# A change to a kernel

A Trainium2 kernel in raw Bass for eight cores. Each change is traced through the code before it is run; then its result is given, and at the end why.

## The inputs

From the reference program:

~~~python
D_MODEL = 2048
BATCH = 4
SEQ = 2048
DEPTH = 2
DEC_BATCH = 32
DEC_SEQ = 1
PAST_LEN = 16384
MIX_WIDTH = D_MODEL
ATTN_WIDTH = MIX_WIDTH // 2
GM_WIDTH = MIX_WIDTH - ATTN_WIDTH
HEAD_DIM = 64
N_HEADS = ATTN_WIDTH // HEAD_DIM
N_KV_HEADS = N_HEADS // 4
GQA_GROUP = N_HEADS // N_KV_HEADS
WINDOW = 128
ROPE_THETA = 10000.0
CHUNK = 128
GM_HEADS = 8
GM_HD = GM_WIDTH // GM_HEADS
D_FF = 11 * D_MODEL // 4
CONV_W = 3
KV_WIDTH = N_KV_HEADS * HEAD_DIM
IN_COLS = ATTN_WIDTH + 2 * KV_WIDTH + 2 * GM_WIDTH
EPS = 1e-6
NEG = -1e30
def setup_inputs(seed: int = 0) -> dict:
    key = jax.random.key(seed)
    ks = jax.random.split(key, 24)
    nrm = lambda k, shape, s: jax.random.normal(k, shape, dtype=jnp.float32) * s
    D = D_MODEL
    return {
        "x_prompt": nrm(ks[0], (BATCH, SEQ, D), 1.0),
        "x_sample": nrm(ks[1], (DEC_BATCH, DEC_SEQ, D), 1.0),
        "cache_k": nrm(ks[2], (DEPTH, DEC_BATCH, WINDOW, N_KV_HEADS, HEAD_DIM), 1.0),
        "cache_v": nrm(ks[3], (DEPTH, DEC_BATCH, WINDOW, N_KV_HEADS, HEAD_DIM), 1.0),
        "state_conv": nrm(ks[4], (DEPTH, DEC_BATCH, CONV_W - 1, D_FF), 1.0),
        "c_prompt": nrm(ks[5], (BATCH, D), 1.0),
        "c_sample": nrm(ks[6], (DEC_BATCH, D), 1.0),
        "w_ada": nrm(ks[7], (DEPTH, D, 6 * D), 0.3 * D ** -0.5),
        "b_ada": nrm(ks[8], (DEPTH, 6 * D), 0.02),
        "g_norm1": 1.0 + nrm(ks[9], (DEPTH, D), 0.02),
        "g_norm2": 1.0 + nrm(ks[10], (DEPTH, D), 0.02),
        "w_in": nrm(ks[11], (DEPTH, D, IN_COLS), D ** -0.5),
        "gm_gain": 1.0 + nrm(ks[12], (DEPTH, GM_WIDTH), 0.02),
        "gm_ws": nrm(ks[13], (DEPTH, GM_HEADS, CHUNK, CHUNK), CHUNK ** -0.5),
        "gm_bs": 1.0 + nrm(ks[14], (DEPTH, GM_HEADS, CHUNK), 0.02),
        "sinks": nrm(ks[15], (DEPTH, N_HEADS), 1.0),
        "w_out": nrm(ks[16], (DEPTH, MIX_WIDTH, D), MIX_WIDTH ** -0.5),
        "w_gate": nrm(ks[17], (DEPTH, D, D_FF), D ** -0.5),
        "w_up": nrm(ks[18], (DEPTH, D, D_FF), D ** -0.5),
        "conv_w": nrm(ks[19], (DEPTH, CONV_W, D_FF), CONV_W ** -0.5),
        "conv_b": nrm(ks[20], (DEPTH, D_FF), 0.02),
        "w_down": nrm(ks[21], (DEPTH, D_FF, D), D_FF ** -0.5),
        "g_final": 1.0 + nrm(ks[22], (D,), 0.02),
    }
~~~

## The kernel

This version passes the check below. Parts that the changes do not touch are left out, as marked.

~~~python
import contextlib
import numpy as np
import concourse.bass as bass
import concourse.mybir as mybir
from concourse.bass_utils import run_bass_kernel_spmd
F32 = mybir.dt.float32
BF16 = mybir.dt.bfloat16
AF = mybir.ActivationFunctionType
ALU = mybir.AluOpType
AX = mybir.AxisListType
D = 2048
NCH = 16
DFF = 5632
NFF = 44
SG = 4
C0 = 124
X0 = 252
PC = 1408
HW = PC - C0 + SG
XW = PC - X0 + SG
# ... lines 21 to 27 left out
ROW = XW * 4
LAYER = [dict(kb=1, qb=2, o0=252, n0=252, f0=254, cut=[252, 640, 1026, 1412], fcut=[254, 640, 1026, 1412]),
         dict(kb=2, qb=3, o0=382, n0=382, f0=384, cut=[382, 727, 1070, 1412], fcut=[384, 727, 1070, 1412])]
def pairs(cut):
    return list(zip(cut[:-1], cut[1:]))
TABLE = [("cT", 80), ("b", 192), ("g", 80), ("cw", 264), ("cb", 88), ("sk", 32), ("skr", 4), ("w00", 16), ("flag", 1),
         ("cos", 13 * 32), ("sin", 13 * 32), ("nsin", 13 * 32)]
TAB = {}
_o = 0
for _n, _w in TABLE:
    TAB[_n] = (_o, _w)
    _o += _w
TABW = _o
TABLE_B = [("ident", 128), ("ones", 128), ("mean", 128), ("mask", 512), ("smask", 136), ("tri", 128), ("bs", 256)]
TABB = {}
_o = 0
for _n, _w in TABLE_B:
    TABB[_n] = (_o, _w)
# ... lines 46 to 52 stand in the diff
        nq, ng = 12 - LAYER[l]["qb"], 12 - LAYER[l]["kb"]
        out += [("kv", l, 0)]
        for t in range(2 * nq + 4):
            if t in (0, nq):
# ... lines 57 to 63 stand in the diff
            if l == 0 and t in ADA_STEPS:
                out += [("ada", 0, 16 + ADA_STEPS.index(t))]
        out += [("u", l, 1), ("u", l, 2)]
        out += [("ada", 0, j) for j in (32, 33)] if l == 0 else []
        out += [("u", l, 3)]
        out += [("ada", 0, j) for j in (34, 35)] if l == 0 else []
        for j in range(4):
            out += [("oa", l, j)]
            out += [("ada", 0, 36 + j)] if l == 0 else []
        out += [("og", l, j) for j in range(4)]
        for fc in range(NFF):
            out += [("gu", l, fc)]
            if 4 <= fc < NFF - 4 and fc % 2 == 0:
                out += [("dn", l, fc // 4 - 1, (fc % 4) // 2)]
            out += [("ada", l, j) for j in ada_late(fc)]
            if l == 0:
                out += [("ada", 1, j) for j in ada_beside(fc)]
# ... lines 81 to 90 left out
SLABS = slab_list()
SLAB = {k: s for s, k in enumerate(SLABS)}
class Counts:
# ... lines 94 to 96 left out
    def sem(self, name):
        if name not in self.handle:
            self.handle[name] = self.es.enter_context(self.nc.semaphore(name))
            self.n[name] = 0
        return self.handle[name]
    def up(self, name, key=None, by=1):
        sem = self.sem(name)
        self.n[name] += by
        self.now[name, key] = self.n[name]
        return sem, by
    def at(self, name, key=None):
        sem = self.sem(name)
        return sem, (self.noted[name, key] if self.noted is not None else 1)
def slab_homes(noted):
    home, before, when = [], [], {}
    inside = [None] * (NS + 2 * FAR)
    for s, key in enumerate(SLABS):
        l, homes = int(s >= SLAB["kv", 1, 0]), range(NS)
# ... lines 115 to 120 left out
        if SLAB["gu", l, 0] <= s < SLAB["dn", l, 9, 0]:
            homes = range(NS + FAR)
        elif SLAB["kv", l, 0] <= s < SLAB["u", l, 0]:
            homes = list(range(NS)) + [NS + FAR, NS + FAR + 1]
        if noted is None:
            q = s % NS
        else:
            q = min(homes, key=lambda i: -1 if inside[i] is None else noted["order", when.get(inside[i], inside[i])])
        home.append(q)
        before.append(inside[q])
        inside[q] = s
    return home, before
def emit(nc, es, noted):
    def din(name, shape):
        return nc.dram_tensor(name, list(shape), F32, kind="ExternalInput").ap()
    def dout(name, shape):
        return nc.dram_tensor(name, list(shape), F32, kind="ExternalOutput").ap()
    w_all = din("w_all", [len(SLABS), 128, 4096])
    x0_d = din("x0", [128, NCH, X0 - C0])
    x_d = din("x", [128, NCH, XW])
# ... lines 141 to 158 left out
    x_keep = nc.dram_tensor("x_keep", [128, NCH, XW], F32, kind="Internal").ap()
    T = Counts(nc, es, noted)
    up, at = T.up, T.at
    pe, act, dve, pool, sp = nc.tensor, nc.scalar, nc.vector, nc.gpsimd, nc.sync
    def sb(name, shape, dt=F32):
        return es.enter_context(nc.sbuf_tensor(name, list(shape), dt))
    x_at = -(-nc.sbuf_base // 32) * 32
    xT = sb("xT", [128, NCH, XW])
# ... lines 167 to 178 left out
    def place(name, off, shape, dt=F32):
        return nc.alloc_sbuf_tensor_at(name, list(shape), dt, offset=stage0 + off)
    ring += [place("far%d" % i, 22432 + 8192 * i, [128, 4096], BF16) for i in range(FAR)]
    def place_away(name, off, shape, dt=F32):
        size = int(np.prod(shape[1:])) * (4 if dt == F32 else 2)
        assert off + size <= NCH * ROW, off + size
        return nc.alloc_sbuf_tensor_at(name, list(shape), dt, offset=x_at + off)
    ring += [place_away("away%d" % i, 8192 * i, [128, 4096], BF16) for i in range(FAR)]
    def tab(name, a=0, b=None):
        o, w = TAB[name]
        return table[:, o + a:o + (w if b is None else b)]
    def tabb(name, a=0, b=None):
        o, w = TABB[name]
        return tableb[:, o + a:o + (w if b is None else b)]
# ... lines 193 to 198 left out
    at_bank = {}
    def nxt():
        b = turn[0]
        turn[0] = (b + 1) % around[0]
        return b
    home, before = slab_homes(noted)
    nth = [1 + home[:s].count(home[s]) for s in range(len(SLABS))]
    finished = [0]
    def done(s, name, key):
        T.now["order", s] = finished[0]
        T.now["done", s] = (name, key)
        finished[0] += 1
    def pool_slab(s):
        if before[s] in [("far", 0), ("far", 1)]:
            nm = (before[s][1], 1)
# ... lines 214 to 220 stand in the diff
                pool.wait_ge(*at(part))
        elif before[s] is not None:
            pool.wait_ge(*(at(*noted["done", before[s]]) if noted is not None else at("ada_mm", 0)))
        pool.dma_start(out=ring[home[s]][:, :], in_=w_all[s]).then_inc(T.sem("slab%d_in" % home[s]), 16)
    def all_kept(engine):
        for part in ("x_kept0", "x_kept1", "x_kept2"):
            engine.wait_ge(*at(part))
        engine.wait_ge(*at("x_kept3", 3))
    def pe_slab(s):
        pe.wait_ge(T.sem("slab%d_in" % home[s]), 16 * nth[s])
    def slab(s, k):
        return ring[home[s]][:, :].rearrange("p (k n) -> p k n", k=k)
    hc = lambda g: g - C0
    xc = lambda g: g - X0
    def pe_ada(l, j):
        s = SLAB["ada", l, j]
        b = nxt()
        at_bank["ada", l, j] = b
        pe_slab(s)
        pe.wait_ge(*at(*busy[b]))
        v = slab(s, 16)
# ... lines 242 to 248 left out
    def dve_ada(l, j):
        b = at_bank["ada", l, j]
# ... lines 251 to 254 left out
                          op=ALU.add).then_inc(*up("ada_add", (l, j)))
    def dve_gain(l, pi):
        off = 16 if pi == 0 else 64
        for j in range(0, 16) if pi == 0 else range(24, 40):
            dve.wait_ge(*at("ada_add", (l, j)))
        dve.scalar_tensor_tensor(out=A5[:, 2 * l + pi, :, :], in0=modT[:, l, off:off + 16, :], scalar=1.0,
                                 in1=tab("g", (2 * pi + l) * 16, (2 * pi + l) * 16 + 16).unsqueeze(2).to_broadcast(
                                     [128, 16, 5]), op0=ALU.add, op1=ALU.mult).then_inc(*up("gain5", (l, pi)))
    NO = REGION - 24960
    sq = [place("sq%d" % i, NO + 3136 * i, [128, 4, 392], BF16) for i in range(2)]
    tn = [place("tn%d" % i, NO + 6272 + 6208 * i, [128, 4, 388]) for i in range(2)]
    rs = [place("rs%d" % i, NO + 18688 + 1568 * i, [128, 392]) for i in range(4)]
    x0 = place("x0", 0, [128, NCH, 128])
    TILES = {(0, 0): [(C0, X0)] + pairs(LAYER[0]["cut"]), (0, 1): pairs(LAYER[0]["cut"]), (1, 0): pairs(LAYER[0]["cut"]),
             (1, 1): pairs(LAYER[1]["cut"]), (2, 0): pairs(LAYER[1]["fcut"])}
# ... lines 270 to 276 stand in the diff
    def x_cols(nm, n, c4):
        a, b = TILES[nm][n]
        if a < X0:
            return x0[:, 4 * c4:4 * c4 + 4, :]
        return xT[:, 4 * c4:4 * c4 + 4, xc(a):xc(b)]
    def norm_act_square(nm, n, c4, ready):
        a, b = TILES[nm][n]
        for name, key in ready:
            act.wait_ge(*at(name, key))
        old = prior(nm, n, 2 - c4)
        if old:
            act.wait_ge(*at("nrm_mm", old))
        act.activation(out=sq[c4 % 2][:, :, 0:b - a], in_=x_cols(nm, n, c4), func=AF.Square).then_inc(
            *up("nrm_sq", (nm, n, c4)))
    def norm_pe_mean(nm, n, c4):
        a, b = TILES[nm][n]
        if c4 == 0:
            at_bank["nrm", nm, n] = 7
            pe.wait_ge(*at(*busy[7]))
        pe.wait_ge(*at("nrm_sq", (nm, n, c4)))
        for j in range(4):
            ins = pe.matmul(bank[7][:, 0:b - a], mean, sq[c4 % 2][:, j, 0:b - a], start=(c4 == 0 and j == 0),
                            stop=(c4 == 3 and j == 3))
        ins.then_inc(*up("nrm_mm", (nm, n, c4)))
        busy[7] = ("nrm_sqrt", (nm, n))
    def norm_act_root(nm, n):
        a, b = TILES[nm][n]
        act.wait_ge(*at("nrm_mm", (nm, n, 3)))
        act.activation(out=rs[n][:, 0:b - a], in_=bank[at_bank["nrm", nm, n]][:, 0:b - a], func=AF.Sqrt,
                       bias=eps[:, 0:1]).then_inc(*up("nrm_sqrt", (nm, n)))
    def norm_dve_root(nm, n):
        a, b = TILES[nm][n]
        dve.wait_ge(*at("nrm_sqrt", (nm, n)))
        dve.reciprocal(out=rs[n][:, 0:b - a], in_=rs[n][:, 0:b - a]).then_inc(*up("nrm_rs", (nm, n)))
    def norm_dve_step(nm, n, c4, h_free):
        l, pi = nm
        a, b = TILES[nm][n]
        w, last = b - a, b == PC + SG
        sh = 0 if pi == 0 else 48
        p = w - SG if last else w
        if c4 == 0:
            dve.wait_ge(*at("nrm_rs", (nm, n)))
            dve.wait_ge(*at(*h_free))
# ... lines 320 to 326 stand in the diff
                          op=ALU.mult).then_inc(*up("nrm_t", (nm, n, c4)))
        if last:
            dve.wait_ge(*at("nrm_t", (nm, n, c4)))
            ch = 4 * c4 + 3
            dve.tensor_scalar(out=hT[:, ch, hc(a):hc(a) + p], in0=t[:, 3, 0:p], scalar1=A5[:, 2 * l + pi, ch, 0:1],
                              scalar2=modT[:, l, sh + ch, 0:1], op0=ALU.mult, op1=ALU.add)
            dve.tensor_tensor(out=t[:, :, p:w], in0=t[:, :, p:w], in1=A5[:, 2 * l + pi, 4 * c4:4 * c4 + 4, 1:5],
                              op=ALU.mult).then_inc(*up("nrm_ts", (nm, c4)))
            dve.wait_ge(*at("nrm_ts", (nm, c4)))
            dve.tensor_tensor(out=hT[:, 4 * c4:4 * c4 + 4, hc(PC):hc(PC) + SG], in0=t[:, :, p:w],
                              in1=modT[:, l, sh + 4 * c4:sh + 4 * c4 + 4, 1:5], op=ALU.add).then_inc(
                *up("h_dve", (nm, n, c4)))
    def norm_dve_flag(nm):
        dve.wait_ge(*at("h_act", (nm, 0, 3)))
        dve.tensor_scalar(out=hT[:, :, hc(382):hc(384)], in0=hT[:, :, hc(382):hc(384)], scalar1=tab("flag"),
                          scalar2=None, op0=ALU.mult).then_inc(*up("h_flag", nm))
    def norm_act_step(nm, n, c4, h_free):
        l, pi = nm
        a, b = TILES[nm][n]
        last = b == PC + SG
# ... lines 347 to 353 stand in the diff
            ch = 4 * c4 + j
            ins = act.activation(out=hT[:, ch, hc(a):hc(a) + p], in_=tn[c4 % 2][:, j, 0:p], func=AF.Identity,
                                 bias=modT[:, l, sh + ch, 0:1], scale=A5[:, 2 * l + pi, ch, 0:1])
        ins.then_inc(*up("h_act", (nm, n, c4)))
    def beside_pe(nm, k):
        if k:
            norm_pe_mean(nm, (k - 1) // 4, (k - 1) % 4)
    def beside_act(nm, k, ready, step):
        n, j = divmod(k, 4)
        if k < 12:
            norm_act_square(nm, n, j, ready)
        if n and j == 0:
            norm_act_root(nm, n - 1)
        if n == 3:
            for c4 in range(4):
# ... lines 369 to 372 left out
    def beside_dve(nm, k, step):
        n, j = divmod(k, 4)
        if n == 3:
            norm_dve_root(nm, 2)
            for c4 in range(4):
                step(2, c4)
        elif n and j:
            if j == 1:
                norm_dve_root(nm, n - 1)
            for c4 in ((0,), (1, 2), (3,))[j - 1]:
                step(n - 1, c4)
        elif n == 2 and nm[1] == 1:
            norm_dve_flag(nm)
    def pe_h(nm, n):
        pe.wait_ge(*at("h_act", (nm, n, 3)))
        if nm == (0, 0) or n == len(TILES[nm]) - 1:
            pe.wait_ge(*at("h_dve", (nm, n, 3)))
        if nm[1] == 1 and n == 0:
            pe.wait_ge(*at("h_flag", nm))
    def tile_of(nm, g):
# ... lines 393 to 407 stand in the diff
            if n == 0:
                act.wait_ge(*at("x_in%d" % c4))
            if i >= 2:
                act.wait_ge(*at("nrm_mm", (nm, turns[i - 2][1], turns[i - 2][0])))
            act.activation(out=sq[i % 2][:, :, 0:b - a], in_=x_cols(nm, n, c4), func=AF.Square).then_inc(
                *up("nrm_sq", (nm, n, c4)))
        def pe_mean(i):
            c4, n = turns[i]
            a, b = TILES[nm][n]
            q = 4 + n
            pe.wait_ge(*at("nrm_sq", (nm, n, c4)))
            for j in range(4):
                ins = pe.matmul(bank[q][:, 0:b - a], mean, sq[i % 2][:, j, 0:b - a], start=(c4 == 0 and j == 0),
                                stop=(c4 == 3 and j == 3))
            ins.then_inc(*up("nrm_mm", (nm, n, c4)))
            at_bank["nrm", nm, n] = q
            busy[q] = ("nrm_sqrt", (nm, n))
        def dve_pair(k):
            ch, last = 2 * k, k == 7
            dve.wait_ge(*at("ada_add", (0, k)))
            dve.scalar_tensor_tensor(out=A5[:, 0, ch:ch + 2, :], in0=modT[:, 0, 16 + ch:18 + ch, :], scalar=1.0,
                                     in1=tab("g", ch, ch + 2).unsqueeze(2).to_broadcast([128, 2, 5]), op0=ALU.add,
                                     op1=ALU.mult).then_inc(*up("gain2", k))
            for n in range(nt):
                a, b = TILES[nm][n]
                w, end = b - a, b == PC + SG
                p = w - SG if end else w
                i = nt * k + n
# ... lines 436 to 439 left out
                src = x0[:, ch:ch + 2, :] if a < X0 else xT[:, ch:ch + 2, xc(a):xc(b)]
                if k == 0:
                    dve.wait_ge(*at("nrm_rs", (nm, n)))
                dve.tensor_tensor(out=t[:, 0:2, 0:w], in0=src, in1=rs[n][:, 0:w].unsqueeze(1).to_broadcast([128, 2, w]),
                                  op=ALU.mult).then_inc(*up("nrm_t", (nm, n, k)))
                dve.wait_ge(*at("nrm_t", (nm, n, k)))
                if n == 0:
                    dve.wait_ge(*at("gain2", k))
                ins = dve.tensor_scalar(out=hT[:, ch + 1, hc(a):hc(a) + p], in0=t[:, 1, 0:p], scalar1=A5[:, 0, ch + 1, 0:1],
                                        scalar2=modT[:, 0, ch + 1, 0:1], op0=ALU.mult, op1=ALU.add)
                if end:
# ... lines 451 to 453 left out
                    ins = dve.tensor_tensor(out=hT[:, ch:ch + 2, hc(PC):hc(PC) + SG], in0=t[:, 0:2, p:w],
                                            in1=modT[:, 0, ch:ch + 2, 1:5], op=ALU.add)
                ins.then_inc(*up("h_dve", mark(i)))
        def act_pair(k):
            ch = 2 * k
            act.wait_ge(*at("gain2", k))
            for n in range(nt):
                a, b = TILES[nm][n]
                p = b - a - SG if b == PC + SG else b - a
                i = nt * k + n
                act.wait_ge(*at("nrm_t", (nm, n, k)))
                act.activation(out=hT[:, ch, hc(a):hc(a) + p], in_=tn[i % 2][:, 0, 0:p], func=AF.Identity,
                               bias=modT[:, 0, ch, 0:1], scale=A5[:, 0, ch, 0:1]).then_inc(*up("h_act", mark(i)))
        def mark(i):
            k, n = divmod(i, nt)
            return (nm, n, 3) if k == 7 else (nm, n, ("pair", k))
        def pe_side():
# ... lines 471 to 473 left out
            for k, j in enumerate(FIRST):
                pe_ada(0, j)
                if k < 4:
                    for n in range(nt):
                        pe_mean(nt * k + n)
            around[0] = 8
        def act_side():
# ... lines 481 to 484 left out
            for i in range(4 * nt):
                act_square(i)
            for n in range(nt):
                norm_act_root(nm, n)
            for k in range(8):
                act_pair(k)
        def dve_side():
# ... lines 492 to 497 left out
            for j in FIRST[:FREE]:
                dve_ada(0, j)
            for n in range(nt):
                norm_dve_root(nm, n)
            for k in range(8):
                for j in FIRST[max(2 * k, FREE):2 * k + 2]:
                    dve_ada(0, j)
                dve_pair(k)
        def pool_side():
            pool.dma_start(out=tableb[:, :], in_=tableb_d).then_inc(*up("tableb_in", None, 16))
            for j in FIRST:
                pool_slab(SLAB["ada", 0, j])
# ... lines 510 to 512 left out
    def mixing_memory(l):
        kb0 = LAYER[l]["kb"]
        groups = list(range(kb0, 11)) + ["s"]
        NG = len(groups)
        WX = PC + SG - LAYER[l]["o0"]
# ... lines 518 to 544 left out
    def pe_gate_unit(l, h, ti):
        s = SLAB["u", l, h // 2]
        a, z = pairs(LAYER[l]["cut"])[ti]
        if h % 2 == 0 and ti == 0:
            pe_slab(s)
        v = slab(s, 16)
# ... lines 551 to 559 left out
    def act_gate_unit(l, h, ti, A):
        a, z = pairs(LAYER[l]["cut"])[ti]
# ... lines 562 to 565 left out
    def attention(l):
        nm = (l, 0)
# ... lines 568 to 571 left out
        kvs = list(range(kb0, 11)) + ["small"]
        qs = list(range(qb0, 11)) + ["small"]
        nq = len(qs)
        WX = PC + SG - o0
# ... lines 576 to 593 left out
        hsq = mem("hsq", [128, NCH, 8], BF16)
        Qz = mem("Qz", [64, 2, 160], BF16)
        Qe = mem("Qe", [64, 2, 32], BF16)
        Ps = mem("Ps", [64, 136], BF16)
        PTs = mem("PTs", [128, 64], BF16)
        PTx = mem("PTx", [8, 64], BF16)
        st = [mem("st%d" % i, [128, 7, 4]) for i in range(3)]
        qb = [mem("qb%d" % i, [128, 512], BF16) for i in range(2)]
        qT = mem("qT", [128, 4, 128], BF16)
        spare = mem("spare", [128, 2])
        kf, ks_, vf, vs_ = [mem("st_" + c, [128, 128]) for c in ("kf", "ks", "vf", "vs")]
        assert offs[0] <= ACTA, offs[0]
        actA = place("actA_%d" % l, ACTA, [128, 8, WX], BF16)
        ac = lambda g: g - o0
        steps = 2 * nq + 4
# ... lines 609 to 615 stand in the diff
            return (p, n - 1) if n else (p - 1, nq - 2) if p else None
        def rope_index(kind, b):
            if b != "small":
                return b - 1
            return 10 + l + (1 if kind == "q" else 0)
        def rows(b):
            return 8 if b == "small" else 128
        def kb_last(n):
            return max(k for k in range(len(kvs)) if k % KB == n % KB)
        def pe_kv(p, n):
            s = SLAB["kv", l, p]
            b = kvs[n]
            R = rows(b)
            q = nxt()
            at_bank["kv", p, n] = q
            if p == 0 and b != "small":
                pe_h(nm, tile_of(nm, 128 * b + 128))
            pe.wait_ge(*at(*busy[q]))
            v = slab(s, 16)
            if p == 0 and b == "small":
                pe.wait_ge(*at("h_small", l))
            cols = (lambda c: hsk[:, c, :]) if b == "small" else (lambda c: hT[:, c, hc(128 * b):hc(128 * b + 128)])
            for c in range(NCH):
                ins = pe.matmul(bank[q][0:R, 0:256], cols(c), v[:, c, :], start=(c == 0), stop=(c == NCH - 1))
            ins.then_inc(*up("kv_mm", (l, p, n)))
            done(s, "kv_mm", (l, p, n))
            busy[q] = ("v_copy", (l, p, n))
        def pe_ktr(p, n):
            b = kvs[n]
            R = rows(b)
            q = nxt()
            at_bank["ktr", p, n] = q
            pe.wait_ge(*at("k_rope", (l, p, n)))
            pe.wait_ge(*at(*busy[q]))
            for i in range(2):
                for par in range(2):
                    ins = pe.transpose(out=bankb[q][64 * par:64 * par + 64, i * 128:i * 128 + R],
                                       in_=kb[n % KB][0:R, i * 64:(i + 1) * 64], identity=ident[0:R, 0:R])
            ins.then_inc(*up("k_tr", (l, p, n)))
            busy[q] = ("k_T", (l, p, n))
        def pe_q(p, n):
# ... lines 657 to 662 left out
            for half in range(2):
                s = SLAB["q", l, p, half]
                if n == 0:
                    pe_slab(s)
                v = slab(s, 8)
# ... lines 668 to 694 left out
        def pe_scores(p, n):
            pe.wait_ge(*at("q_Ts" if qs[n] == "small" else "q_T", (l, p, n)))
            if qs[n] == "small":
                q = nxt()
                at_bank["s", p, n, 0] = q
                pe.wait_ge(*at("k_T", (l, p, len(kvs) - 1)))
                pe.wait_ge(*at("v_copy", (l, p, len(kvs) - 1)))
# ... lines 702 to 783 left out
        def pe_gv(ps, n):
# ... lines 785 to 789 left out
            g0 = hc(PC) if b == "s" else hc(128 * b)
            for half in range(2):
                s = SLAB["gv", l, ps, half]
                if n == 0:
                    pe_slab(s)
                v = slab(s, 8)
# ... lines 796 to 799 left out
                    done(s, "gv_mm", (l, ps, n))
            ins.then_inc(*up("gv_mm", (l, ps, n)))
            busy[q] = ("gv_gelu", (l, ps, n))
        def pe_side():
            around[0], turn[0] = 6, 0
            pe_slab(SLAB["kv", l, 0])
            early = 2 if l else 0
            if early:
                for t in range(6):
                    pe_kv(0, t)
                for t in range(early):
                    pe_q(0, t)
                for t in range(len(kvs)):
                    pe_ktr(0, t)
# ... lines 814 to 822 stand in the diff
                if inside(t - 2):
                    pe_qtr(*pn(t - 2))
                if early <= t and inside(t):
                    pe_q(*pn(t))
                if gv_at(t):
# ... lines 828 to 839 stand in the diff
                    pe_ptr(*pn(t - 3))
                if ada_at(t):
                    pe_ada(0, ada_at(t))
                if inside(t - 2):
                    pe_scores(*pn(t - 2))
            around[0] = 8
        def act_table(func):
            k = 0 if func == AF.Exp else 1
            act.activation(out=spare[:, k:k + 1], in_=eps[:, 0:1], func=func)
        def act_exp(p, n):
            if qs[n] == "small":
                q = at_bank["s", p, n, 0]
                s = st[2]
                act.wait_ge(*at("nm", (l, p, n, 1)))
                if p:
# ... lines 855 to 898 left out
        def act_o(p, n):
# ... lines 900 to 903 left out
            if b == "small":
# ... lines 905 to 907 left out
                act.activation(out=actA[:, 4 * p:4 * p + 4, ac(PC):ac(PC) + SG], in_=src[:, :, 4:8],
# ... lines 909 to 912 left out
        def act_kv(p, n):
            b = kvs[n]
            R = rows(b)
            q = at_bank["kv", p, n]
            act.wait_ge(*at("k_rope", (l, p, n)))
            dst = Vsm[p][0:8, :] if b == "small" else V[p][:, b - kb0, :]
            if l and p and n == 0:
                all_kept(act)
            if b in (10, "small"):
                f = vf if b == 10 else vs_
                if p:
                    act.wait_ge(*at("kv_out", (l, 0)))
                act.activation(out=f[0:R, :], in_=bank[q][0:R, 128:256], func=AF.Copy).then_inc(*up("v_f32", (l, p, n)))
            act.activation(out=dst, in_=bank[q][0:R, 128:256], func=AF.Copy).then_inc(*up("v_copy", (l, p, n)))
        def act_kT(p, n):
            b = kvs[n]
            R = rows(b)
            q = at_bank["ktr", p, n]
            act.wait_ge(*at("k_tr", (l, p, n)))
            dst = ksm[p][:, :, :] if b == "small" else KT[p][:, :, (b - kb0) * 128:(b - kb0 + 1) * 128]
            act.activation(out=dst, in_=bankb[q][:, 0:256].rearrange("p (i n) -> p i n", i=2)[:, :, 0:R],
                           func=AF.Copy).then_inc(*up("k_T", (l, p, n)))
        def act_gelu(ps, n):
            R = SG if M["groups"][n] == "s" else 128
            act.wait_ge(*at("gv_mm", (l, ps, n)))
            if l and n == ps == 0:
                all_kept(act)
            src = bank[at_bank["gv", ps, n]][0:R, :]
            if M["groups"][n] not in (10, "s"):
                src = src.rearrange("p (h c) -> p h c", h=4)
            act.activation(out=M["gelu"](ps, n), in_=src, func=AF.Gelu_apprx_tanh).then_inc(*up("gv_gelu", (l, ps, n)))
# ... lines 944 to 955 stand in the diff
                    act_qT(*pn(t - 2))
                if inside(t - 3):
                    act_exp(*pn(t - 3))
                    if gv_at(t) or u_at(t):
                        act_table(AF.Gelu_apprx_tanh)
                if gv_at(t):
# ... lines 962 to 971 stand in the diff
                    act_pT(*pn(t - 3))
        last_rope = []
        def dve_rope(key, src, dst, nh, R, ri):
            if last_rope:
                dve.wait_ge(*at(*last_rope[-1]))
            x = src.rearrange("p (h a f) -> p h a f", h=nh, a=2)
            cb = tab("cos", ri * 32, ri * 32 + 32)[0:R, :].unsqueeze(1).to_broadcast([R, 2 * nh, 32])
            sn = tab("sin", ri * 32, ri * 32 + 32)[0:R, :].unsqueeze(1).to_broadcast([R, nh, 32])
            ns = tab("nsin", ri * 32, ri * 32 + 32)[0:R, :].unsqueeze(1).to_broadcast([R, nh, 32])
            a = ta[0:R, 0:64 * nh]
            b = tb[0:R, 0:64 * nh].rearrange("p (h a f) -> p h a f", h=nh, a=2)
            dve.tensor_tensor(out=a.rearrange("p (g f) -> p g f", f=32), in0=src.rearrange("p (g f) -> p g f", f=32),
                              in1=cb, op=ALU.mult)
            dve.tensor_tensor(out=b[:, :, 0, :], in0=x[:, :, 1, :], in1=ns, op=ALU.mult)
            dve.tensor_tensor(out=b[:, :, 1, :], in0=x[:, :, 0, :], in1=sn, op=ALU.mult).then_inc(*up("rope_t", key))
            dve.wait_ge(*at("rope_t", key))
            return dve.tensor_tensor(out=dst, in0=a, in1=tb[0:R, 0:64 * nh], op=ALU.add)
        def dve_small_h():
            dve.wait_ge(*at("h_act", (nm, len(TILES[nm]) - 1, 3)))
            dve.wait_ge(*at("h_dve", (nm, len(TILES[nm]) - 1, 3)))
            for dst, g in ((hsk, 128 * kb0 - 4), (hsq, qh)):
                dve.tensor_copy(out=dst[:, :, 0:4], in_=hT[:, :, hc(g):hc(g) + 4])
                ins = dve.tensor_copy(out=dst[:, :, 4:8], in_=hT[:, :, hc(PC):hc(PC) + SG])
            ins.then_inc(*up("h_small", l))
        def dve_k(p, n):
            b = kvs[n]
            R = rows(b)
            q = at_bank["kv", p, n]
            dve.wait_ge(*at("kv_mm", (l, p, n)))
            if n >= KB:
                dve.wait_ge(*at("k_tr", (l, p, n - KB)))
            elif p:
                dve.wait_ge(*at("k_tr", (l, p - 1, kb_last(n))))
            dst = kb[n % KB][0:R, :]
            if b in (10, "small"):
                f = kf if b == 10 else ks_
                if p:
                    dve.wait_ge(*at("kv_out", (l, p - 1)))
                dve_rope((l, "k", p, n), bank[q][0:R, 0:128], f[0:R, :], 2, R, rope_index("k", b)).then_inc(
                    *up("k_f32", (l, p, n)))
                dve.wait_ge(*at("k_f32", (l, p, n)))
                dve.tensor_copy(out=dst, in_=f[0:R, :]).then_inc(*up("k_rope", (l, p, n)))
            else:
                dve_rope((l, "k", p, n), bank[q][0:R, 0:128], dst, 2, R, rope_index("k", b)).then_inc(
                    *up("k_rope", (l, p, n)))
            last_rope.append(("k_rope", (l, p, n)))
# ... lines 1018 to 1104 left out
            b = M["groups"][n]
            R = SG if b == "s" else 128
            g = M["gelu"](ps, n)
            flat = b in (10, "s")
            dve.wait_ge(*at("gv_gelu", (l, ps, n)))
            if n == ps == 0:
                dve.memset(M["ssq"][:, :, :], 0.0).then_inc(*up("gv_zero", l))
                dve.wait_ge(*at("gv_zero", l))
            else:
                dve.wait_ge(*at("gv_ssq", (l, ps, n - 1) if n else (l, ps - 1, NG - 1)))
            o = M["junk"][0:R, :] if flat else M["junk"][0:R, :].rearrange("p (h c) -> p h c", h=4)
            dve.scalar_tensor_tensor(out=o, in0=g, scalar=1.0, in1=g, op0=ALU.mult, op1=ALU.mult,
                                     accum_out=M["ssq"][0:R, n, ps:ps + 1]).then_inc(*up("gv_ssq", (l, ps, n)))
        def dve_side():
# ... lines 1119 to 1129 stand in the diff
                        dve_pnorm(*pn(t - 3), 0)
                if gv_at(t - 1):
                    dve_gv(*gv_at(t - 1))
                if inside(t - 3):
# ... lines 1134 to 1141 stand in the diff
                    dve_pT(*pn(t - 3))
                if ada_at(t):
                    dve_ada(0, ada_at(t))
            if gv_at(steps - 1):
                dve_gv(*gv_at(steps - 1))
        def pool_caches(p):
            if p:
                pool.wait_ge(*at("pv_mm", (l, p - 1, nq - 1)))
            elif l:
                pool.wait_ge(*at("down_mm", (0, 10, 15, 2)))
                pool.wait_ge(*at("keep_out", 0))
            pool.dma_start(out=cK[:, :, :].rearrange("p k n -> p (k n)"), in_=ckT_d[l, p]).then_inc(
                *up("cache_in", (l, p, 0), 16))
            pool.dma_start(out=cV[:, :, :].rearrange("p k n -> p (k n)"), in_=cv_d[l, p]).then_inc(
                *up("cache_in", (l, p), 16))
        def pool_side():
            for key in SLABS[SLAB["kv", l, 0]:SLAB["u", l, 0]]:
                pool_slab(SLAB[key])
                if key in [("gv", l, 0, 1), ("gv", l, 1, 1)]:
                    pool_caches(key[2])
        def sp_side():
# ... lines 1163 to 1166 left out
            for p in range(2):
                n10, nsm = len(kvs) - 2, len(kvs) - 1
# ... lines 1169 to 1179 left out
    def dve_into_x(l, gate, m, b, a, z, wait, mark):
        w = z - a
        p = w - SG if z == PC + SG else w
        dve.wait_ge(*at(*wait))
        ins = dve.scalar_tensor_tensor(out=xT[:, m, xc(a):xc(a) + p], in0=bank[b][:, 0:p],
                                       scalar=modT[:, l, gate + m, 0:1], in1=xT[:, m, xc(a):xc(a) + p], op0=ALU.mult,
                                       op1=ALU.add)
        if z == PC + SG:
            ins = dve.tensor_copy(out=sacc[:, m, :], in_=bank[b][:, p:w])
        ins.then_inc(*up(*mark))
    def dve_samples(l, gate, wait, key, m0=0, m1=NCH):
# ... lines 1191 to 1194 left out
        dve.tensor_tensor(out=xT[:, m0:m1, xc(PC):xc(PC) + SG], in0=xT[:, m0:m1, xc(PC):xc(PC) + SG],
                          in1=sacc[:, m0:m1, :], op=ALU.add).then_inc(*up("x_s2", key))
    def pe_out(l, kind, act_of, order, tiles, extra):
        seen = []
        o0 = LAYER[l]["o0"]
        for n, (j, ti) in enumerate(order):
            s = SLAB[kind, l, j]
# ... lines 1202 to 1205 left out
            v = slab(s, 8)
# ... lines 1207 to 1218 left out
    def gated_mlp(l, nm2, actA, nq, M):
# ... lines 1220 to 1223 left out
        WX = PC + SG - o0
        ac = lambda g: g - o0
        tiles = pairs(L["cut"])
# ... lines 1227 to 1231 left out
        banks_s = [list(range(qb0, qb0 + 4)), list(range(qb0 + 4, qb0 + 8)), list(range(qb0 + 8, 11))]
# ... lines 1233 to 1289 left out
        def act_side():
# ... lines 1291 to 1303 left out
            for k in range(13):
                ready = [("x_s2", (l, "og", k - 8))] if k >= 8 else [("out_add", (l, "og", 4 * (k % 4) + 3, k // 4))]
                beside_act(nm2, k, ready, lambda n, c4: norm_act_step(nm2, n, c4, ("u_mm", (l, 7, 2))))
        def dve_gate(h):
            for x, blocks in enumerate(banks_s):
# ... lines 1309 to 1314 left out
                if x == 2:
                    dve.tensor_tensor(out=A[h][:, 0:nh], in0=bank[q][:, 256:256 + nh], in1=A[h][:, 0:nh], op=ALU.mult)
                    ins = dve.tensor_tensor(out=A[h][:, ac(PC):ac(PC) + SG], in0=bank[q][:, 264:264 + SG],
                                            in1=A[h][:, ac(PC):ac(PC) + SG], op=ALU.mult)
                ins.then_inc(*up("sg_gate", (l, h, x)))
        def dve_side():
# ... lines 1321 to 1326 left out
            for n in [NG - 1, NG - 2] + list(range(NG - 2)):
# ... lines 1328 to 1366 left out
            for k in range(13):
# ... lines 1368 to 1373 left out
                beside_dve(nm2, k, lambda n, c4: norm_dve_step(nm2, n, c4, ("u_mm", (l, 7, 2))))
        def pool_side():
            for key in SLABS[SLAB["u", l, 0]:SLAB["gu", l, 0]]:
                pool_slab(SLAB[key])
        def sp_side():
            def come_back(k):
                m, end = back[k], back[k + 1]
                src = x_keep[:, m:end, xc(o0):XW] if l else x_d[:, m:end, :]
                sp.dma_start(out=xT[:, m:end, xc(o0):XW] if l else xT[:, m:end, :], in_=src).then_inc(
# ... lines 1383 to 1398 left out
    def channel_mlp(l, nm2, nm_next):
# ... lines 1400 to 1403 left out
        WF = PC + SG - f0
# ... lines 1405 to 1424 left out
        def pe_down(g, m, ti):
            s = SLAB["dn", l, g, m // 8]
# ... lines 1427 to 1432 left out
            v = slab(s, 4)
# ... lines 1434 to 1440 left out
        def pe_last(m, ti):
# ... lines 1442 to 1445 left out
            for g in (9, 10):
                s = SLAB["dn", l, g, m // 8]
# ... lines 1448 to 1451 left out
                v = slab(s, 4)
# ... lines 1453 to 1459 left out
        def pe_gate(fc, ti):
            a, z = tiles[ti]
            v = slab(SLAB["gu", l, fc], 32)
# ... lines 1463 to 1472 left out
        def pe_up(fc, ti):
            a, z = tiles[ti]
            v = slab(SLAB["gu", l, fc], 32)
# ... lines 1476 to 1483 left out
            done(SLAB["gu", l, fc], "up_mm", (l, fc, ti))
        def pe_side():
            for part in turns:
                fc = part[0][0]
                dn = downs(fc)
                if part[0][1] == 0:
                    pe_slab(SLAB["gu", l, fc])
# ... lines 1491 to 1512 left out
        def act_tap0(fc, ti):
# ... lines 1514 to 1519 left out
            old = c_before(fc, ti)
            if old:
                act.wait_ge(*at("glu", old))
# ... lines 1523 to 1530 left out
        def act_side():
# ... lines 1532 to 1537 left out
            for k in range(13):
                ready = [("x_s2", (l, "dn", 10, k - 8))] if k >= 8 else [("down_add", (l, 10, 4 * (k % 4) + 3, k // 4))]
                beside_act(nm_next, k, ready, final_act if nm_next[0] == 2 else
                           lambda n, c4: norm_act_step(nm_next, n, c4, ("up_mm", (l, NFF - 1, 2))))
# ... lines 1542 to 1567 left out
        def dve_side():
# ... lines 1569 to 1605 left out
            for k in range(13):
# ... lines 1607 to 1611 left out
                beside_dve(nm_next, k, final_dve if nm_next[0] == 2 else
                           lambda n, c4: norm_dve_step(nm_next, n, c4, ("up_mm", (l, NFF - 1, 2))))
        AT_ONCE = (2, 3)
        def final_dve(n, c4):
# ... lines 1616 to 1618 left out
            if n == 2 and c4 in AT_ONCE:
                for ch in range(4 * c4, 4 * c4 + 4):
                    v = xT[:, ch, xc(a):xc(z)]
# ... lines 1622 to 1625 left out
            v = xT[:, 4 * c4:4 * c4 + 4, xc(a):xc(z)]
            dve.tensor_tensor(out=v, in0=v, in1=rs[n][:, 0:z - a].unsqueeze(1).to_broadcast([128, 4, z - a]),
                              op=ALU.mult).then_inc(*up("fin_t", (n, c4)))
        def final_act(n, c4):
# ... lines 1630 to 1633 left out
            for j in range(4):
                ch = 4 * c4 + j
                v = xT[:, ch, xc(a):xc(z)]
                ins = act.activation(out=v, in_=v, func=AF.Copy, scale=tab("g", 64 + ch, 65 + ch))
            ins.then_inc(*up("fin_y", (n, c4)))
        def pool_side():
            for key in SLABS[SLAB["gu", l, 0]:SLAB["dn", l, 10, 1] + 1]:
                pool_slab(SLAB[key])
        def sp_side():
# ... lines 1643 to 1653 left out
            if l == 1:
                for n, (a, z) in enumerate(tiles):
                    for c4 in range(4):
                        sp.wait_ge(*(at("fin_z", c4) if n == 2 and c4 in AT_ONCE else at("fin_y", (n, c4))))
                        sp.dma_start(out=y_o[:, 4 * c4:4 * c4 + 4, a - f0:z - f0],
                                     in_=xT[:, 4 * c4:4 * c4 + 4, xc(a):xc(z)]).then_inc(*up("y_out", (n, c4), 16))
# ... lines 1660 to 1663 left out
            else:
                for ti, (a, z) in enumerate(tiles[:2]):
                    a = max(a, LAYER[1]["o0"])
                    sp.wait_ge(*at("down_add", (l, 10, 15, ti)))
                    sp.dma_start(out=x_keep[:, :, xc(a):xc(z)], in_=xT[:, :, xc(a):xc(z)]).then_inc(
                        *up("x_kept%d" % ti, None, 16))
                a, z = tiles[2]
                for c4 in range(4):
                    sp.wait_ge(*at("x_s2", (l, "dn", 10, c4)))
                    sp.dma_start(out=x_keep[:, 4 * c4:4 * c4 + 4, xc(a):xc(z)],
                                 in_=xT[:, 4 * c4:4 * c4 + 4, xc(a):xc(z)]).then_inc(
# ... lines 1675 to 1681 left out
    return T.now
# ... lines 1683 to 1696 left out
def _cols(a):
    return np.ascontiguousarray(a.reshape(-1, 128).T)
def _slab(key, w):
    kind, l = key[0], key[1]
    if kind == "ada":
# ... lines 1702 to 1722 left out
def kernel(**inputs):
# ... lines 1724 to 1816 left out
    res = run_bass_kernel_spmd(_NC_CACHE["nc"], in_maps, core_ids=list(range(8)))
# ... lines 1818 to 1845 left out
~~~

## The check

Each version is built for the chip and then run in the instruction-level simulator with its race detector on. The run must end, and the outputs must be finite and agree with the reference within bounds. A version can fail by a data race, a semaphore race, a deadlock, NaN or inf, wrong values, a read of memory that it has not written, or a refusal by the build. The simulator fills memory that was never written with NaN and refuses most reads of bytes that still belong to an earlier tile. The race detector takes semaphore waits and drains, with what follows from them, as order. Queue order serves between TensorE's matmuls and transposes, except in the row-tile case below; on another engine it does not order a compute instruction's write after an earlier compute instruction's read, whatever the distance. It also counts as data races, when nothing orders them, two engines on one PSUM bank and 32-partition quadrant, reads included; two matmuls from different row tiles of one tiling mode into one bank and quadrant; and two Pool instructions in which different Q7 cores both read or both write the same 16 partitions, the cores being counted from each operand's start partition. A wait on an engine's compute instruction covers its earlier compute instructions. Most reads of SBUF or PSUM bytes last written under another tensor's name are refused, padding included.

## Change 1, to the kernel above

~~~diff
--- before.py
+++ after.py
@@ -46,7 +46,7 @@
     _o += _w
 TABBW = _o
 FIRST = [j + k for j in range(8) for k in (8, 0)]
-ADA_STEPS = list(range(2, 9)) + list(range(15, 24))
+ADA_STEPS = list(range(4, 11)) + list(range(15, 24))
 def slab_list():
     out = [("ada", 0, j) for j in FIRST]
     for l in range(2):
@@ -57,7 +57,7 @@
                 out += [("q", l, t // nq, half) for half in range(2)]
             if t in (2, 2 + ng):
                 out += [("gv", l, (t - 2) // ng, half) for half in range(2)]
-            if t == 1:
+            if t == (1 if l else 4):
                 out += [("kv", l, 1)]
             if t == 2 * nq + 1:
                 out += [("u", l, 0)]
@@ -214,7 +214,7 @@
             pool.wait_ge(*at("h_act", (nm, 2, 3)))
             pool.wait_ge(*at("h_dve", (nm, 2, 3)))
         elif before[s] == ("away", 0):
-            pool.wait_ge(*at("nrm_t", ((0, 0), 3, 7)))
+            pool.wait_ge(*at("nrm_t", ((0, 0), 3, 3)))
         elif before[s] == ("away", 1):
             pool.wait_ge(*at("nrm_t", ((1, 0), 2, 0)))
             for part in ("x_kept0", "x_kept1", "x_kept2"):
@@ -270,7 +270,7 @@
     norm_seq = [(0, 0), (0, 1), (1, 0), (1, 1), (2, 0)]
     def prior(nm, n, k):
         i = norm_seq.index(nm)
-        steps = [(norm_seq[0], t, 3) for t in range(len(TILES[norm_seq[0]]))]
+        steps = [(norm_seq[0], t, 3) for t in range(3)] + [(norm_seq[0], 3, c) for c in range(4)]
         steps += [(m, t, c) for m in norm_seq[1:i + 1] for t in range(len(TILES[m])) for c in range(4)]
         j = steps.index((nm, n, 0)) - k
         return steps[j] if j >= 0 else None
@@ -320,7 +320,7 @@
         old = prior(nm, n, 2 - c4)
         if old:
             dve.wait_ge(*at("h_act", old))
-            if TILES[old[0]][old[1]][1] == PC + SG:
+            if old[0] == (0, 0) or TILES[old[0]][old[1]][1] == PC + SG:
                 dve.wait_ge(*at("h_dve", old))
         t = tn[c4 % 2]
         dve.tensor_tensor(out=t[:, :, 0:w], in0=x_cols(nm, n, c4), in1=rs[n][:, 0:w].unsqueeze(1).to_broadcast([128, 4, w]),
@@ -347,7 +347,7 @@
         p = b - a - SG if last else b - a
         sh = 0 if pi == 0 else 48
         if c4 == 0:
-            act.wait_ge(*at("gain5", (l, pi)))
+            act.wait_ge(*(at("gain2", 7) if nm == (0, 0) else at("gain5", (l, pi))))
             act.wait_ge(*at(*h_free))
         act.wait_ge(*at("nrm_t", (nm, n, c4)))
         for j in range(3 if last else 4):
@@ -393,15 +393,21 @@
         return [n for n, (a, b) in enumerate(TILES[nm]) if a < g <= b][0]
     def prologue():
         nm = (0, 0)
-        nt = len(TILES[nm])
+        nt = len(TILES[nm]) - 1
         FREE = 6
+        cut = xc(TILES[nm][nt][0])
         turns = [(c4, n) for c4 in range(4) for n in range(nt)]
         def sp_side():
             sp.dma_start(out=table[:, :], in_=table_d).then_inc(*up("table_in", None, 16))
             sp.dma_start(out=x0[:, :, :], in_=x0_d).then_inc(*up("x0_in", None, 16))
             for c4 in range(4):
-                sp.dma_start(out=xT[:, 4 * c4:4 * c4 + 4, :], in_=x_d[:, 4 * c4:4 * c4 + 4, :]).then_inc(
+                sp.dma_start(out=xT[:, 4 * c4:4 * c4 + 4, 0:cut], in_=x_d[:, 4 * c4:4 * c4 + 4, 0:cut]).then_inc(
                     *up("x_in%d" % c4, None, 16))
+            s = SLAB["ada", 0, FIRST[-1]]
+            sp.wait_ge(T.sem("slab%d_in" % home[s]), 16 * nth[s])
+            for c4 in range(4):
+                sp.dma_start(out=xT[:, 4 * c4:4 * c4 + 4, cut:XW], in_=x_d[:, 4 * c4:4 * c4 + 4, cut:XW]).then_inc(
+                    *up("x_end_in%d" % c4, None, 16))
         def act_square(i):
             c4, n = turns[i]
             a, b = TILES[nm][n]
@@ -609,7 +615,9 @@
         pn = lambda g: divmod(g, nq)
         inside = lambda g: 0 <= g < 2 * nq
         gv_at = lambda t: divmod(t - 2, NG) if 0 <= t - 2 < 2 * NG else None
-        kv_at = lambda t: t - 1 if 0 <= t - 1 < len(kvs) else None
+        ahead = len(kvs) if l else 7
+        later = [(0, n) for n in range(ahead, len(kvs))] + [(1, n) for n in range(len(kvs))]
+        kv_at = lambda t: later[t - 2 + l] if 0 <= t - 2 + l < len(later) else None
         u_at = lambda t: [divmod(2 * (t - 2 * nq - 1) + k, 3) for k in range(2)] if t > 2 * nq else []
         ada_at = lambda t: 16 + ADA_STEPS.index(t) if l == 0 and t in ADA_STEPS else None
         def before(p, n):
@@ -814,9 +822,11 @@
                     if t in (1, 3, 5, 6):
                         pe_kv(0, {1: 6, 3: 7, 5: 8, 6: 9}[t])
             else:
-                for t in range(len(kvs) + 1):
-                    if t < len(kvs):
+                for t in range(ahead + 1):
+                    if t < ahead:
                         pe_kv(0, t)
+                    if 1 <= t < 5:
+                        norm_pe_mean(nm, 3, t - 1)
                     if t >= 1:
                         pe_ktr(0, t - 1)
             for t in range(steps):
@@ -828,12 +838,12 @@
                     pe_gv(*gv_at(t))
                 if inside(t - 4):
                     pe_values(*pn(t - 4))
-                if kv_at(t) is not None:
-                    if t == 1:
+                if kv_at(t):
+                    if kv_at(t) == (1, 0):
                         pe_slab(SLAB["kv", l, 1])
-                    pe_kv(1, kv_at(t))
-                if kv_at(t - 1) is not None:
-                    pe_ktr(1, kv_at(t - 1))
+                    pe_kv(*kv_at(t))
+                if kv_at(t - 1):
+                    pe_ktr(*kv_at(t - 1))
                 for unit in u_at(t):
                     pe_gate_unit(l, *unit)
                 if inside(t - 3):
@@ -944,12 +954,19 @@
         def act_side():
             if l:
                 act.wait_ge(*at("keep_out", 0))
-            for t in range(len(kvs) + 1):
-                if t < len(kvs):
+            for t in range(ahead + 1):
+                if t < ahead:
                     act_kv(0, t)
+                if l == 0 and 1 <= t < 5:
+                    norm_act_square(nm, 3, t - 1, [("x_end_in%d" % (t - 1), None)])
+                if l == 0 and t == 5:
+                    norm_act_root(nm, 3)
                 if t >= 1:
                     act_kT(0, t - 1)
             for t in range(steps):
+                if l == 0 and t < 2:
+                    for c4 in ((0, 1), (2, 3))[t]:
+                        norm_act_step(nm, 3, c4, ("gain2", 7))
                 if inside(t - 3):
                     act_table(AF.Exp)
                 if inside(t - 2):
@@ -962,10 +979,10 @@
                     act_gelu(*gv_at(t))
                 if inside(t - 4):
                     act_o(*pn(t - 4))
-                if kv_at(t) is not None:
-                    act_kv(1, kv_at(t))
-                if kv_at(t - 1) is not None:
-                    act_kT(1, kv_at(t - 1))
+                if kv_at(t):
+                    act_kv(*kv_at(t))
+                if kv_at(t - 1):
+                    act_kT(*kv_at(t - 1))
                 for unit in u_at(t):
                     act_gate_unit(l, *unit, M["A"])
                 if inside(t - 3):
@@ -1119,11 +1136,18 @@
             if l:
                 dve.wait_ge(*at("keep_out", 0))
             dve.memset(Qz[:, :, :], 0.0).then_inc(*up("Qz_zero", l))
-            for t in range(len(kvs)):
-                if t == len(kvs) - (4 if l else 1):
+            for t in range(ahead):
+                if l and t == len(kvs) - 4:
                     dve_small_h()
                 dve_k(0, t)
+                if l == 0 and t == 4:
+                    norm_dve_root(nm, 3)
             for t in range(steps):
+                if l == 0 and t < 2:
+                    for c4 in ((0, 1), (2, 3))[t]:
+                        norm_dve_step(nm, 3, c4, ("gain2", 7))
+                if l == 0 and t == 2:
+                    dve_small_h()
                 if inside(t - 3):
                     dve_max(*pn(t - 3))
                     if qs[pn(t - 3)[1]] != "small":
@@ -1134,8 +1158,8 @@
                     dve_pnorm(*pn(t - 3), 1)
                 if inside(t - 1):
                     dve_q(*pn(t - 1))
-                if kv_at(t) is not None:
-                    dve_k(1, kv_at(t))
+                if kv_at(t):
+                    dve_k(*kv_at(t))
                 if inside(t - 2) and pn(t - 2)[1] == nq - 1:
                     dve_small_q(pn(t - 2)[0])
                 if inside(t - 3):
~~~

### Trace

1. Inventory of the diff.
- `ADA_STEPS` moves its first seven steps from 2..8 to 4..10, still 16 entries.
- `slab_list` puts `("kv", 0, 1)` at t = 4 for layer 0.
- `pool_slab`: slot away 0 now waits on `nrm_t ((0,0),3,3)`.
- `prior` lists tiles 0..2 with c = 3, and tile 3 with c = 0..3.
- `norm_dve_step` also waits on `h_dve` when the old step is in (0,0).
- `norm_act_step` waits on `gain2` 7 for (0,0).
- `prologue`: `nt` is 3. SP loads xT columns 0:cut, then cut:XW under `x_end_in0..3`.
- `attention`: `ahead`, `later` and a tuple-valued `kv_at`.
- PE, ACT and DVE loops: the norm of tile 3 is interleaved with the first seven kv blocks (bank 7, `sq`, `tn`, `rs[3]`, `nrm_*`). The norm steps go at t = 0 and 1, and `dve_small_h` at t = 2.

2. Tiles. TILES[(0,0)] is (124,252), (252,640), (640,1026), (1026,1412). `cut` = 1026 - 252 = 774, and XW = 1160. The two groups of SP loads cover 0:774 and 774:1160, without a gap or an overlap. Tile 3 reads `xT` from 774 on. `norm_act_square` waits on `x_end_in%d` with t-1 = c4, the same four channels. The read is covered.

3. SP waits on the load of the last FIRST slab before it issues the tail. Pool issues all of FIRST in its prologue with no need of the tail, since prologue means and pairs use tiles 0..2 only. No cycle comes from that wait.

4. Do seven blocks stay inside tiles 0..2? For l = 0, kvs is 1..10 and small, and ahead = 7 gives blocks 1..7. Block 7 ends at 1024, and `tile_of` gives tile 2 because 640 < 1024 <= 1026. Block 8 ends at 1152, in tile 3, so `pe_h` waits on `h_act` and `h_dve` of (nm,3,3). Its `pe_kv` is at t = 2, after the norm steps of t = 0 and 1. This is sound.

5. Reuse of `sq`. The prologue has 12 turns. i = 10 is (c4 3, n 1) in sq[0], and i = 11 is (3, 2) in sq[1]. Tile 3, c4 = 0: `prior(nm,3,2)` is index 3 - 2 = 1, that is ((0,0),1,3), the user of sq[0]. c4 = 1 gives ((0,0),2,3), the user of sq[1]. c4 = 2 gives (3,0) and c4 = 3 gives (3,1). All match.

6. Reuse of `tn`. The last prologue uses are i = 22 (k 7, n 1) in tn[0] and i = 23 (n 2) in tn[1]. `mark` names them (nm,1,3) and (nm,2,3), the same results as `prior`. DVE also reads those tiles, and the new `old[0] == (0, 0)` clause waits for `h_dve`. For nm (0,1), c4 = 0 goes back to (3,2) and tn[0], whose `h_dve` exists because tile 3 is last. The keys exist.

7. Bank 7. `pe_mean` uses q = 4 + n = 4, 5, 6. `norm_pe_mean` for tile 3 uses bank 7 and waits on `busy[7]`, whose initial value is in left-out lines. The attention rotation is `around[0], turn[0] = 6, 0`, so banks 0..5 are turned over by kv and ktr. `norm_act_root` reads bank 7 after `nrm_mm (nm,3,3)`. No conflict is seen.

8. Does each engine's order in the first loop fit the others'? The loops are written out for l = 0.
PE: t=0 kv0; t=1 kv1, mean0, ktr0; t=2 kv2, mean1, ktr1; t=3 kv3, mean2, ktr2; t=4 kv4, mean3, ktr3; t=5 kv5, ktr4.
ACT: t=0 `act_kv` 0; t=1 `act_kv` 1, square0, kT0; t=2 and t=3 likewise; t=4 `act_kv` 4, square3, kT3; t=5 `act_kv` 5, then `norm_act_root(nm, 3)`, then kT4.
DVE: `dve_k` 0, 1, 2, 3, 4, then `norm_dve_root(nm, 3)`, then `dve_k` 5, 6.

9. PE and ACT at t = 4. mean3 waits on `nrm_sq (nm,3,3)`, which ACT issues after `act_kv(0,4)`. That waits on k_rope 4, from `dve_k(0,4)`, which DVE reaches. PE's kv4 comes before mean3. So `nrm_mm (nm,3,3)` is reached, and so is PE's kv5, which needs a free bank: each turnover depends on v_copy or k_T entries that ACT has issued earlier. Nothing stops up to here.

10. DVE after `dve_k(0,4)`: the line is `if l == 0 and t == 4: norm_dve_root(nm, 3)`, and its first instruction is `dve.wait_ge(*at("nrm_sqrt", (nm, n)))` with n = 3. Only `norm_act_root(nm, 3)` on ACT gives that count, the fourth `nrm_sqrt`; the prologue gives three. On ACT it stands under `if l == 0 and t == 5:`, after `if t < ahead: act_kv(0, t)` with t = 5 < 7.

11. What does `act_kv(0,5)` wait for? Its first wait is `act.wait_ge(*at("k_rope", (l, p, n)))` with key (0,0,5), the sixth `k_rope`. That increment comes from `dve_k(0, 5)`, which DVE issues at t = 5, after the root of t = 4. The sequence closes on itself: DVE waits for `nrm_sqrt` 4 before `dve_k` 5, and ACT waits for k_rope 5 before it issues `nrm_sqrt` 4. The Trainium skill, "PSUM — Partial Sum Buffer", says that the ScalarE and VectorE queues are strict FIFO, so neither engine passes its wait.

12. Can another increment meet either wait? `up("k_rope", ...)` is only in `dve_k`, and `up("nrm_sqrt", ...)` only in `norm_act_root`. The threshold comes from `noted`, the exact count. Later tiles are behind the same blocked queues. The block is unconditional.

13. Remaining places, briefly. In `kv_at`, l = 1 uses later[t-1] with `ahead` 11, the old schedule; l = 0 starts at t = 2, and (1,0) falls at t = 6, after its slab's place at t = 4. Tuples are truthy, so `if kv_at(t)` is right. `gain2` 7 as `h_free` gives DVE its own wait on A5, and gives ACT the whole gain. Away 0 waits on `nrm_t ((0,0),3,3)`, behind all squares and DVE reads of the old x; it would be sound but is never reached. Other writers into the xT bytes during layer 0 (mixing memory) are partly in left-out lines.

14. Weighing. The rings, banks and indices close; the riskiest of them, reuse of `tn`, closes at `old[0] == (0, 0)`. The one fault is the crossed order at t = 4 and t = 5 in layer 0's first loop: DVE's root before `dve_k` 5, against ACT's root after `act_kv` 5. It is certain on every schedule and no race is seen before it. The forecast is that the run stops with DVE and ACT waiting on each other.

Verdict before the run: it deadlocks (chance of passing: 3 in 100).

### Result

The version deadlocked.

~~~text
DeadlockException: Deadlock detected!
simulate(): machine quiescent with 5 timeline(s) still parked — deadlock:
  Core 0: DVE waits for ACT, ACT waits for DVE.
  Core 0: DVE is stuck at I-4717 (EventSemaphore, just before kernel.py:310): nrm_sqrt (Sem123) is 3 and must be >= 4. ACT I-4041 (Activation, kernel.py:305) would add 1, but comes 3 instructions after I-4038, where ACT is stuck; 12 more instructions would add to it.
  Core 0: ACT is stuck at I-4038 (EventSemaphore, just before kernel.py:936): k_rope (Sem131) is 5 and must be >= 6. DVE I-4725 (TensorTensor, kernel.py:1005) would add 1, but comes 8 instructions after I-4717, where DVE is stuck; 36 more instructions would add to it.
  Core 0: SP is stuck at I-5955 (EventSemaphore, just before kernel.py:1190): h_small (Sem150) is 0 and must be >= 1. DVE I-4780 (TensorCopy, kernel.py:1011) would add 1, but comes 63 instructions after I-4717, where DVE is stuck; 1 more instruction would add to it.
  Core 0: PL is stuck at I-5916 (EventSemaphore, just before kernel.py:224): nrm_t (Sem125) is 24 and must be >= 28. DVE I-4738 (TensorTensor, kernel.py:326) would add 1, but comes 21 instructions after I-4717, where DVE is stuck; 39 more instructions would add to it.
  Core 0: PE is stuck at I-1222 (EventSemaphore, just before kernel.py:660): k_rope (Sem131) is 5 and must be >= 6. DVE I-4725 (TensorTensor, kernel.py:1005) would add 1, but comes 8 instructions after I-4717, where DVE is stuck; 36 more instructions would add to it.
~~~

## Trying a fix

Steps 10 and 11 found this: DVE at line 310 has `nrm_sqrt` 3 and needs 4, while ACT at line 936 has `k_rope` 5 and needs 6. SP, Pool and PE only follow. The repair must issue `dve_k(0, 5)` before DVE's root, matching ACT's t = 5.

~~~diff
--- before.py
+++ after.py
@@ -1141,5 +1141,5 @@
                     dve_small_h()
                 dve_k(0, t)
-                if l == 0 and t == 4:
+                if l == 0 and t == 5:
                     norm_dve_root(nm, 3)
             for t in range(steps):
~~~

With `dve_k(0, 5)` issued first, ACT passes `act_kv(0, 5)` and reaches its root; `nrm_mm` for tile 3 comes from PE at t = 4, so DVE's root is served. Pool's wait for `nrm_t` 28 ends at DVE's t = 1, before DVE needs anything from `pe_q`. No new count or space is used. The remaining risk is an overlap of `tn`, `rs` or the tail of `xT` with attention buffers in left-out lines, which the deadlock would have hidden. Chance of passing: 80 in 100.

The patched version passed the check.

The run confirms that the crossed waits are gone and that no second fault shows in the simulator; the patched version was not run on a chip. The patch cures the fault and keeps the whole change, giving up only a root placed before `dve_k(0, 5)`. "The repair must issue `dve_k(0, 5)` before DVE's root" is too strong: the code also offers `norm_act_root(nm, 3)` ahead of `act_kv(0, 5)` on ACT, untested. The forecast's doubt about overlaps guessed at left-out lines.

## Why change 1 failed

The deciding rule is that two in-order queues must not each wait for an instruction behind the other's wait. The order comes from the code, and strict FIFO for ScalarE and VectorE from the PSUM skill page. Before the change, the prologue issued the roots of all four tiles, so no root stood among the kv blocks. A chip would hang too, since the other instructions that would add to either semaphore are behind the same blocked queues (not run).

The trace in hindsight. The forecast was right, by the real cause. Steps 10 and 11 decided it, with step 8's unrolled queues.

Two statements in step 13 are false. It gives `ahead` as 11 for l = 1, but kvs there is blocks 2..10 and small, so `ahead` is 10; the schedule it describes is unchanged by that. It also says of the away 0 wait that it "is never reached". Pool is stuck at an `nrm_t` wait with 24 against 28, likely this one: 3 tiles times 8 pairs, plus 4 steps of tile 3. The wait is reached; its count is not.

Step 7 rests on the left-out initial value of `busy[7]`. The pass of the patched version settles for the simulator the doubts on bank 7, `sq`, `tn` and the away 0 reuse. The trace named no second fault, and the run showed none.

To carry over. When work is interleaved into per-engine loops that are written separately, write out each engine's order around each new cross-engine handoff. Check that a consumer's wait does not stand before work which the producer's queue needs earlier, here DVE's root against `dve_k` of the next block.
